# Expert row gather and scatter widened from CAP partitions to all 128, with the index tables padded

A Trainium2 kernel in Tile, reviewed for correctness before it was run.

## The reference

~~~python
import jax, jax.numpy as jnp
from jax import lax
import numpy as np
D_MODEL = 1024
BATCH = 1
SEQ = 512
DEPTH = 1
D_PLE = 256
EPS = 1e-6
GLA_HEADS = 4
GLA_DK = 64
GLA_DV = 128
GLA_LOWRANK = 16
GLA_TAU = 16.0
GLA_CHUNK = 64
GLA_QK = GLA_HEADS * GLA_DK
GLA_V = GLA_HEADS * GLA_DV
CONV_WIDTH = D_MODEL // 2
CONV_K = 3
D_MIX = GLA_V + CONV_WIDTH
IN_SPLIT_SIZES = (GLA_QK, GLA_QK, GLA_V, GLA_V, GLA_LOWRANK, CONV_WIDTH, CONV_WIDTH, CONV_WIDTH)
D_IN = sum(IN_SPLIT_SIZES)
IN_SPLIT_POINTS = tuple(int(c) for c in np.cumsum(IN_SPLIT_SIZES)[:-1])
N_GROUPS = 4
EXPERTS_PER_GROUP = 4
N_EXPERTS = N_GROUPS * EXPERTS_PER_GROUP
TOP_K = 2
D_EXPERT = D_MODEL // 2
kernel_name = "hymba_gla_shortconv_hiermoe_ple"
def rms_norm(x, g):
    xf = x.astype(jnp.float32)
    y = xf * lax.rsqrt(jnp.mean(xf * xf, axis=-1, keepdims=True) + EPS)
    return (y * g.astype(jnp.float32)).astype(x.dtype)
def gla_chunked(q, k, v, log_a):
    q, k, v, log_a = (t.astype(jnp.float32) for t in (q, k, v, log_a))
    b, h, s, dk = q.shape
    dv = v.shape[-1]
    n = s // GLA_CHUNK
    def to_chunks(t):
        return jnp.moveaxis(t.reshape(b, h, n, GLA_CHUNK, t.shape[-1]), 2, 0)
    causal = jnp.tril(jnp.ones((GLA_CHUNK, GLA_CHUNK), dtype=bool))[None, None, :, :, None]
    def step(state, inp):
        qc, kc, vc, ac = inp
        cum = jnp.cumsum(ac, axis=2)
        o_inter = jnp.einsum('bhld,bhde->bhle', qc * jnp.exp(cum), state)
        diff = cum[:, :, :, None, :] - cum[:, :, None, :, :]
        decay = jnp.exp(jnp.where(causal, diff, -jnp.inf))
        scores = jnp.einsum('bhtd,bhsd,bhtsd->bhts', qc, kc, decay)
        o_intra = jnp.einsum('bhts,bhse->bhte', scores, vc)
        last = cum[:, :, -1:, :]
        k_dec = kc * jnp.exp(last - cum)
        new_state = jnp.exp(last[:, :, 0, :])[..., None] * state + jnp.einsum('bhld,bhle->bhde', k_dec, vc)
        return new_state, o_inter + o_intra
    state0 = jnp.zeros((b, h, dk, dv), jnp.float32)
    _, out = lax.scan(step, state0, (to_chunks(q), to_chunks(k), to_chunks(v), to_chunks(log_a)))
    return jnp.moveaxis(out, 0, 2).reshape(b, h, s, dv)
def causal_depthwise_conv(u, w):
    return lax.conv_general_dilated(
        u, w[:, None, :].astype(u.dtype), window_strides=(1,),
        padding=[(CONV_K - 1, 0)], dimension_numbers=('NWC', 'WIO', 'NWC'),
        feature_group_count=u.shape[-1])
def hybrid_mixer(h, w_in, w_gla_gate, b_gla_gate, g_gla_out, w_conv, w_out):
    b, s, _ = h.shape
    proj = h @ w_in
    q, k, v, g, a_low, conv_b, conv_c, conv_u = jnp.split(proj, IN_SPLIT_POINTS, axis=-1)
    def heads(t, d):
        return t.reshape(b, s, GLA_HEADS, d).transpose(0, 2, 1, 3)
    log_a = jax.nn.log_sigmoid((a_low @ w_gla_gate + b_gla_gate).astype(jnp.float32)) / GLA_TAU
    o = gla_chunked(heads(q, GLA_DK) * (GLA_DK ** -0.5), heads(k, GLA_DK),
                    heads(v, GLA_DV), heads(log_a, GLA_DK))
    o = rms_norm(o, g_gla_out).astype(h.dtype)
    y_gla = o.transpose(0, 2, 1, 3).reshape(b, s, GLA_V) * jax.nn.silu(g)
    y_conv = conv_b * causal_depthwise_conv(conv_c * conv_u, w_conv)
    return jnp.concatenate([y_gla, y_conv], axis=-1) @ w_out
def hier_moe(h, w_group, b_group, w_router, b_router, w_gate, w_up, w_down):
    b, s, d = h.shape
    t = h.reshape(b * s, d)
    n_tok = t.shape[0]
    group_logits = (t @ w_group + b_group).astype(jnp.float32)
    group_prob = jax.nn.softmax(group_logits, axis=-1)
    p_grp, g_sel = lax.top_k(group_prob, 1)
    exp_logits = (t @ w_router + b_router).astype(jnp.float32).reshape(n_tok, N_GROUPS, EXPERTS_PER_GROUP)
    in_group = jnp.take_along_axis(exp_logits, g_sel[:, :, None], axis=1)[:, 0]
    top_p, top_i = lax.top_k(jax.nn.softmax(in_group, axis=-1), TOP_K)
    weights = p_grp * top_p / jnp.sum(top_p, axis=-1, keepdims=True)
    expert_id = g_sel * EXPERTS_PER_GROUP + top_i
    combine = jnp.einsum('tke,tk->te', jax.nn.one_hot(expert_id, N_EXPERTS, dtype=jnp.float32), weights).astype(t.dtype)
    y = jnp.zeros_like(t)
    for e in range(N_EXPERTS):
        hid = jax.nn.silu(t @ w_gate[e]) * (t @ w_up[e])
        y = y + combine[:, e:e + 1] * (hid @ w_down[e])
    return y.reshape(b, s, d)
def setup_inputs(seed: int = 0) -> dict:
    key = jax.random.key(seed)
    ks = jax.random.split(key, 24)
    f32 = jnp.float32
    def nrm(k, shape, scale):
        return jax.random.normal(k, shape, f32) * scale
    def gain(k, shape):
        return 1.0 + 0.02 * jax.random.normal(k, shape, f32)
    L = DEPTH
    return {
        "x": nrm(ks[0], (BATCH, SEQ, D_MODEL), 1.0),
        "p": nrm(ks[1], (DEPTH, BATCH, SEQ, D_PLE), 1.0),
        "g_mix": gain(ks[2], (L, D_MODEL)),
        "w_in": nrm(ks[3], (L, D_MODEL, D_IN), D_MODEL ** -0.5),
        "w_gla_gate": nrm(ks[4], (L, GLA_LOWRANK, GLA_QK), GLA_LOWRANK ** -0.5),
        "b_gla_gate": nrm(ks[5], (L, GLA_QK), 0.1),
        "g_gla_out": gain(ks[6], (L, GLA_DV)),
        "w_conv": nrm(ks[7], (L, CONV_K, CONV_WIDTH), CONV_K ** -0.5),
        "w_out": nrm(ks[8], (L, D_MIX, D_MODEL), D_MIX ** -0.5),
        "g_moe": gain(ks[9], (L, D_MODEL)),
        "w_group": nrm(ks[10], (L, D_MODEL, N_GROUPS), D_MODEL ** -0.5),
        "b_group": nrm(ks[11], (L, N_GROUPS), 0.01),
        "w_router": nrm(ks[12], (L, D_MODEL, N_EXPERTS), D_MODEL ** -0.5),
        "b_router": nrm(ks[13], (L, N_EXPERTS), 0.01),
        "w_exp_gate": nrm(ks[14], (L, N_EXPERTS, D_MODEL, D_EXPERT), D_MODEL ** -0.5),
        "w_exp_up": nrm(ks[15], (L, N_EXPERTS, D_MODEL, D_EXPERT), D_MODEL ** -0.5),
        "w_exp_down": nrm(ks[16], (L, N_EXPERTS, D_EXPERT, D_MODEL), D_EXPERT ** -0.5),
        "g_ple": gain(ks[17], (L, D_MODEL)),
        "w_ple_gate": nrm(ks[18], (L, D_MODEL, D_MODEL), D_MODEL ** -0.5),
        "w_ple_proj": nrm(ks[19], (L, D_PLE, D_MODEL), D_PLE ** -0.5),
        "g_final": gain(ks[20], (D_MODEL,)),
    }
def reference(x, p, g_mix, w_in, w_gla_gate, b_gla_gate, g_gla_out, w_conv, w_out,
              g_moe, w_group, b_group, w_router, b_router, w_exp_gate, w_exp_up, w_exp_down,
              g_ple, w_ple_gate, w_ple_proj, g_final):
    for i in range(DEPTH):
        h = rms_norm(x, g_mix[i])
        x = x + hybrid_mixer(h, w_in[i], w_gla_gate[i], b_gla_gate[i], g_gla_out[i], w_conv[i], w_out[i])
        h = rms_norm(x, g_moe[i])
        x = x + hier_moe(h, w_group[i], b_group[i], w_router[i], b_router[i],
                         w_exp_gate[i], w_exp_up[i], w_exp_down[i])
        gate = jax.nn.sigmoid(rms_norm(x, g_ple[i]) @ w_ple_gate[i])
        x = x + gate * (p[i] @ w_ple_proj[i])
    return rms_norm(x, g_final)
_drawn_inputs = setup_inputs
def setup_inputs(seed=0):
    import zlib
    import numpy as np
    out = dict(_drawn_inputs(seed))
    spreads = {}
    factors = {'b_gla_gate': 2.73,
     'g_gla_out': 5.081,
     'g_moe': 3.58,
     'b_group': 4.377,
     'b_router': 8.0,
     'g_ple': 8.0,
     'g_final': 2.952}
    for name, (base, spread) in spreads.items():
        noise = np.random.default_rng([zlib.crc32(name.encode()), seed]).standard_normal(out[name].shape)
        drawn = base * np.exp(spread * noise) if base else spread * noise
        out[name] = __import__('jax').numpy.asarray(drawn.astype(out[name].dtype))
    for name, factor in factors.items():
        out[name] = (out[name] * factor).astype(out[name].dtype)
    return out
~~~

## The kernel before

This version passed the check below.

Parts that the change does not touch are left out, as marked.

~~~python
from contextlib import ExitStack
import concourse.bass as bass
import concourse.tile as tile
from concourse import mybir
from concourse.masks import make_identity
from concourse._compat import with_exitstack
F32 = mybir.dt.float32
F32R = mybir.dt.float32r
BF16 = mybir.dt.bfloat16
I32 = mybir.dt.int32
U8 = mybir.dt.uint8
AF = mybir.ActivationFunctionType
OP = mybir.AluOpType
AX = mybir.AxisListType
PSUM = bass.MemoryType.PSUM
P = 128
S = 512
D = 1024
NT = S // P
NK = D // P
NP = 2
DK = 64
DV = 128
RANK = 16
TAU = 16.0
NE = 16
NG = 4
EPG = 4
DE = 512
DPLE = 256
EPS = 1e-6
OUT_OF_RANGE = 4096.0
CAP = 88
CH = 2112
HALF = 512
REST = (0,) * 8 + (2,) * 4 + (6,) * 4
CAPS = (6,) * 12 + (5,) * 4
# ... lines 38 to 44 left out
class Stream:
# ... lines 46 to 48 left out
    def add_slots(self, pool, n):
        self.free += [(pool, f"raw{i}") for i in range(n)]
        self.load()
    def add(self, src, r0, nk, c0, cn, c1=None, c1n=0, gain=None):
        self.specs.append((src, r0, nk, c0, cn, c1, c1n, gain))
    def slot(self, cols, dt=F32):
        at = self.free.pop(0)
        return at, at[0].tile([P, cols], dt, tag=at[1], name=at[1])
# ... lines 57 to 83 left out
    def split(self, hi=None, lo=None, eng=None, later=False):
        eng = eng or self.nc.vector
        raw, n, w, i, at, gain = self.loaded.pop(0)
        if hi is None:
            hi = self.hl.tile([P, n * w], F32R, tag="hi", name="hi")
            lo = self.hl.tile([P, n * w], F32R, tag="lo", name="lo")
# ... lines 90 to 123 left out
def hymba_layer(ctx, tc, x, p, g_mix, w_in, w_gla_gate, b_gla_gate, g_gla_out, w_conv, w_out,
# ... lines 125 to 131 left out
    def pool(stack, name, bufs, **kw):
        return stack.enter_context(tc.tile_pool(name=name, bufs=bufs, **kw))
# ... lines 134 to 140 left out
    h2d = dram.tile([S, D], F32, name="h2d")
    xd = dram.tile([S + P, D], F32, name="xd")
    def mm_ps(name):
        return ps.tile([P, HALF], F32, tag="mm", name=name)
    def aux_ps(name):
        return psa.tile([P, HALF], F32, tag="aux", name=name)
# ... lines 147 to 150 left out
    W = Stream(nc, hlp, 6)
    def add_columns(src, c0, c1=None, c1n=0, gain=None):
        for i in range(2):
            W.add(src, HALF * i, 4, c0, HALF, c1, c1n, gain if gain is None else gain[:, 4 * i:4 * i + 4])
    xt = [ring.tile([P, 2 * D], F32, tag=f"x{i}", name=f"xs{i}") for i in range(2)]
    def X(t):
        return xt[t // 2][:, (t % 2) * D:(t % 2 + 1) * D]
    ident = consts.tile([P, P], F32, name="ident")
    ones = consts.tile([P, P], F32, name="ones")
    neghalf = consts.tile([P, 1], F32, name="neghalf")
    epst = consts.tile([P, 1], F32, name="epst")
    gmoe = consts.tile([P, D], F32, name="gmoe")
    cst = consts.tile([P, 40], F32, name="cst")
    wr = consts.tile([P, NK, 20], F32, name="wr")
    brt = consts.tile([P, 20], F32, name="brt")
    lg = consts.tile([P, NT, 20], F32, name="lg")
    later = consts.tile([P, 5, 4, 4], U8, name="later")
    ohg = consts.tile([P, NT, NG], F32, name="ohg")
    Aa, Af = (consts.tile([P, NT, NG, EPG], BF16, name=f"A{i}") for i in range(2))
    key = consts.tile([P, NT, NE], F32, name="key")
    iota1 = consts.tile([P, CAP], BF16, name="iota1")
    vals = consts.tile([P, NT, NE, 5], BF16, name="vals")
    onesb = consts.tile([P, P], BF16, name="onesb")
    trib = consts.tile([P, P], BF16, name="trib")
    rtp = pool(ctx, "rtp", 2)
    def make_routing():
        small_i = dict(allow_small_or_imprecise_dtypes=True)
        ge.iota(iota1, pattern=[[1, CAP]], base=1, channel_multiplier=0, **small_i)
        ge.iota(vals[:, :, :, 0], pattern=[[0, NT], [0, NE]], base=0, channel_multiplier=1, **small_i)
        ge.iota(vals[:, :, :, 1], pattern=[[P, NT], [0, NE]], base=-int(OUT_OF_RANGE), channel_multiplier=0, **small_i)
        ge.memset(onesb, 1.0)
        ge.affine_select(trib, onesb, pattern=[[1, P]], compare_op=OP.is_gt, fill=0.0, base=0, channel_multiplier=-1)
# ... lines 183 to 185 left out
    def norm_rows(v, junk, name):
        s2 = small.tile([P, 2], F32, tag="s2", name="s2" + name)
# ... lines 188 to 190 left out
        m = small.tile([P, 1], F32, tag="ms", name="ms" + name)
        ve.scalar_tensor_tensor(m, s2[:, 0:1], EPS, s2[:, 1:2], op0=OP.add, op1=OP.add)
        r = small.tile([P, 1], F32, tag="rstd", name="rs" + name)
        ge.tensor_tensor(r, m, neghalf, op=OP.pow)
# ... lines 195 to 204 left out
    def t2k(name, dt=F32):
        return t2.tile([P, HALF], dt, tag="t2", name=name)
    def txk(name, dt=F32):
        return tx.tile([P, HALF], dt, tag="tx", name=name)
    hTh = hp.tile([P, NK, S], F32R, name="hTh")
    hTl = hp.tile([P, NK, S], F32R, name="hTl")
# ... lines 211 to 220 left out
    rows = mc.tile([P, P], F32, name="rows")
    wg = mc.tile([RANK, 256], F32, name="wg")
# ... lines 223 to 254 left out
    def warm(n, pw):
        for _ in range(n):
            pe.matmul(pw[:, :P], ones, ones, start=True, stop=True)
    pw = mm_ps("pw")
    def fold_gain():
# ... lines 260 to 278 left out
    masks = {b: mc.tile([P, P // 2], U8, name=f"mask{b}") for b in (1, 2, 4, 8, 16, 32, 64)}
    cmask = txk("cmask").rearrange("p (c t) -> p c t", t=P)
    def make_masks():
        mi, mj, mxo, mgt = (txk(f"mi{i}", I32)[:, :P] for i in range(4))
        ge.iota(mi, pattern=[[0, P]], base=0, channel_multiplier=1)
        ge.iota(mj, pattern=[[1, P]], base=0, channel_multiplier=0)
# ... lines 285 to 294 left out
    at_ = [mc.tile([P, RANK], F32, name=f"at{t}") for t in range(NT)]
# ... lines 296 to 379 left out
    def decay1(pr):
        pz = aux_ps(f"pz{pr}")
        pe.matmul(pz, wg[:, tok(pr)], aT, start=True, stop=True)
        ab, m = dc[pr] = txk(f"ab{pr}"), txk(f"m{pr}")
        se.activation(ab, pz, AF.Abs, bias=bgla[:, pr:pr + 1])
        ve.tensor_scalar(m, pz, bgla[:, pr:pr + 1], 0.0, op0=OP.add, op1=OP.min)
    def decay2(pr):
        ab, m = dc[pr]
# ... lines 388 to 390 left out
        cu = t2k(f"cum{pr}")
        ve.tensor_tensor_scan(cu, cmask.rearrange("p c t -> p (c t)"), m, 0.0, op0=OP.mult, op1=OP.add)
        cum.append(cu)
    def a_all():
# ... lines 395 to 400 left out
    two = mc.tile([P, 2], F32, name="two")
# ... lines 402 to 411 left out
    scs = ring.tile([P, 2 * D], F32, tag="raw3", name="scs")
# ... lines 413 to 432 left out
    def lev_mul(b):
        R = qz[lv.index(b) % 2]
# ... lines 435 to 441 left out
    def scores(b, cc):
        R = qz[lv.index(b) % 2]
        pl = aux_ps(f"pl{b}_{cc}").rearrange("p (c h t) -> p c h t", c=2, t=64)
        for i in range(2):
            c = 2 * cc + i
            for pr in range(NP):
                pe.matmul(pl[:, i, 2 * pr:2 * pr + 2, :], fac[b][pr][:, tok(c)], R[pr][:, c], start=True, stop=True)
        for i in range(2):
            n = 64 // b
# ... lines 451 to 457 left out
    def diag(cc):
        pd = aux_ps(f"pdg{cc}")
        for i in range(2):
            for pr in range(NP):
                pe.matmul(pd[:, 4 * i + 2 * pr:4 * i + 2 * pr + 2], qk[pr][:, tok(2 * cc + i)], two, start=True, stop=True)
        for i in range(2):
            ve.tensor_tensor(sc[2 * cc + i], idb, pd[:, 4 * i:4 * i + 4, None].to_broadcast([P, 4, P]), op=OP.mult)
# ... lines 465 to 474 left out
    def state_mul(pr):
        e = qE[pr]
        El.append(mc.tile([P, NT], F32, name=f"el{pr}"))
# ... lines 478 to 480 left out
    Sst = [mc.tile([P, DV], F32, name=f"S{pr}") for pr in range(NP)]
    kdT = {}
    def k_tr(c):
# ... lines 484 to 486 left out
        kdT[c] = mw.tile([P, 256], F32, tag="kdT", name=f"kdT{c}")
        ve.tensor_copy(kdT[c], pk[:, :256])
    to, po_ = [], {}
    def o_mm(c):
        po = po_[c] = [aux_ps(f"po{c}_{hf}") for hf in range(2)]
        for pr in range(NP):
            for hf in range(2):
                h = 2 * pr + hf
                hs = slice(64 * hf, 64 * hf + 64)
                o_ = po[hf][:, tok(pr)]
                pe.matmul(o_, vt[c][:, tok(h)], sc[c][:, h, :], start=True, stop=(c == 0))
                if c:
                    pe.matmul(o_, Sst[pr][hs, :], qE[pr][hs, tok(c)], start=False, stop=True)
        to.append(X(c)[:, half(1)])
        for hf in range(2):
            ve.tensor_copy(to[c][:, 256 * hf:256 * hf + 256], po[hf][:, :256])
    def state(c):
        pd = aux_ps(f"pd{c}")
        for h in range(4):
            hs = slice(64 * (h % 2), 64 * (h % 2) + 64)
            pe.matmul(pd[hs, tok(h // 2)], kdT[c][:, h * DK:(h + 1) * DK], vt[c][:, tok(h)], start=True, stop=True)
        for pr in range(NP):
            ds_ = pd[:, tok(pr)]
            if c == 0:
                ve.tensor_copy(Sst[pr], ds_)
            else:
                ve.scalar_tensor_tensor(Sst[pr], Sst[pr], El[pr][:, c:c + 1], ds_, op0=OP.mult, op1=OP.add)
    osq = {}
    def o_sq(c):
        osq[c] = txk(f"sq{c}")
        se.activation(osq[c], to[c], AF.Square)
    def o_ms(c):
        pm = aux_ps(f"pm{c}")
        pe.matmul(pm, ones, osq[c], start=True, stop=True)
        se.activation(osq[c], pm, AF.Ln, scale=1.0 / DV, bias=epst)
        se.activation(osq[c], osq[c], AF.Exp, scale=-0.5)
# ... lines 523 to 549 left out
    def u_out(i, pj):
        cus.append(mw.tile([P, S + 2], F32, tag="cu", name=f"cu{i}", bufs=4))
        ge.memset(cus[i][:, 0:2], 0.0)
        ve.tensor_mul(cus[i][:, 2:], pj, cT[i])
    def conv(i):
        cu, w_ = cus[i], [wcv[:, j * 4 + i:j * 4 + i + 1] for j in range(3)]
        ve.tensor_scalar(cT[i], cu[:, 2:], w_[2], None, op0=OP.mult)
        ve.scalar_tensor_tensor(cT[i], cu[:, 1:S + 1], w_[1], cT[i], op0=OP.mult, op1=OP.add)
        ve.scalar_tensor_tensor(cT[i], cu[:, 0:S], w_[0], cT[i], op0=OP.mult, op1=OP.add)
    y01, yc23 = {}, {}
    def y_tiles():
        y01["c"] = ring.tile([P, 2 * D], F32R, tag="raw3", name="yc01")
        y01["g"] = ring.tile([P, 2 * D], F32R, tag="raw4", name="yg01")
# ... lines 563 to 601 left out
    W.specs += [lambda: read_p(), lambda: keep(pTt, F32R)]
    W.add(w_ple_proj[0], 0, 2, 0, D)
    add_columns(w_exp_gate[0, 0], 0)
    for e in range(NE):
# ... lines 606 to 610 left out
        for ci in range(2):
            W.add(w_exp_down[0, e], 0, 4, HALF * ci, HALF)
    sy.dma_start(xd[S:], x[:P])
    merged(proj_steps([f"pC{i}" for i in range(4)], c_out), gla[:12])
# ... lines 615 to 677 left out
                pe.matmul(pp, a[k, t], b_, start=(k + n == 0), stop=(k == NK - 1 and n == 2))
        xv = X(t)[:, half(ci)]
        ve.tensor_add(xv, xv, pp)
    x1T, h2, s2m, rs_moe = {}, {}, {}, {}
    def x1_tr(t, i):
        pt = mm_ps(f"px_{t}_{i}")
        for k in range(4):
            pe.transpose(pt[:, tok(k)], X(t)[:, i * HALF + k * P:i * HALF + (k + 1) * P], ident)
        x1T[t, i] = mw.tile([P, HALF], F32, tag="cu", name=f"x1T{t}{i}", bufs=4)
        se.copy(x1T[t, i], pt)
    def square0(t):
        h2[t] = h2[0] if t == 3 else [t2k(f"h2_{t}_{i}") for i in range(2)]
        s2m[t] = small.tile([P, 2], F32, tag="s2", name=f"s2moe{t}")
        se.activation(h2[t][0], X(t)[:, half(0)], AF.Square, scale=D ** -0.5, accum_out=s2m[t][:, 0:1])
    def square1(t):
        v = X(t)[:, half(1)]
        ve.scalar_tensor_tensor(h2[t][1], v, 1.0 / D, v, op0=OP.mult, op1=OP.mult, accum_out=s2m[t][:, 1:2])
        m = small.tile([P, 1], F32, tag="ms", name=f"msmoe{t}")
        ve.scalar_tensor_tensor(m, s2m[t][:, 0:1], EPS, s2m[t][:, 1:2], op0=OP.add, op1=OP.add)
        rs_moe[t] = small.tile([P, 1], F32, tag="rstd", name=f"rsmoe{t}")
        ge.tensor_tensor(rs_moe[t], m, neghalf, op=OP.pow)
    def norm_moe(t):
        for i in range(2):
            ve.scalar_tensor_tensor(h2[t][i], X(t)[:, half(i)], rs_moe[t], gmoe[:, half(i)],
                                    op0=OP.mult, op1=OP.mult)
            sy.dma_start(h2d[tok(t), half(i)], h2[t][i])
    plog = {}
    def logits(t, ks=range(NK)):
        if 0 in ks:
            plog[t] = mm_ps(f"plog{t}")
        pl = plog[t]
        for k in ks:
            pe.matmul(pl[:, :20], x1T[t, k // 4][:, tok(k % 4)], wr[:, k, :], start=(k == 0), stop=(k == NK - 1))
        if NK - 1 in ks:
            ve.scalar_tensor_tensor(lg[:, t, :], pl[:, :20], rs_moe[t], brt, op0=OP.mult, op1=OP.add)
    def route(t):
        lv_ = lg[:, t, :].rearrange("p (s j) -> p s j", j=4)
        one, two = lv_[:, :, :, None].to_broadcast([P, 5, 4, 4]), lv_[:, :, None, :].to_broadcast([P, 5, 4, 4])
        gt = rtp.tile([P, 5, 4, 4], F32, tag="gt", name=f"gt{t}")
        geq = rtp.tile([P, 5, 4, 4], F32, tag="geq", name=f"geq{t}")
        ve.tensor_tensor(gt, one, two, op=OP.is_gt)
        ve.tensor_tensor(geq, one, two, op=OP.is_ge)
        ve.copy_predicated(gt, later, geq)
        won = rtp.tile([P, 5, 4], F32, tag="won", name=f"won{t}")
        ve.tensor_reduce(won, gt, axis=AX.X, op=OP.add)
        og = ohg[:, t, :]
        ve.tensor_scalar(og, won[:, 0, :], 3.5, None, op0=OP.is_gt)
        ogb = og[:, :, None].to_broadcast([P, NG, EPG])
        ve.scalar_tensor_tensor(Aa[:, t], won[:, 1:5, :], 2.5, ogb, op0=OP.is_gt, op1=OP.mult)
        ve.scalar_tensor_tensor(Af[:, t], won[:, 1:5, :], 3.5, ogb, op0=OP.is_gt, op1=OP.mult)
    def rank(t):
        pr_ = mm_ps(f"prank{t}")
        av = Aa.rearrange("p t g e -> p t (g e)")
        for u in range(t + 1):
            pe.matmul(pr_[:, :NE], trib if u == t else onesb, av[:, u], start=(u == 0), stop=(u == t))
        ve.scalar_tensor_tensor(key[:, t], pr_[:, :NE], 1.0, av[:, t], op0=OP.add, op1=OP.mult)
        for e in range(2):
            ve.tensor_scalar(oh01[e][:, t, :], iota1, key[:, t, e:e + 1], None, op0=OP.is_equal)
    oh01 = [rtp.tile([P, NT, CAP], BF16, name=f"oh{i}", bufs=1) for i in range(2)]
    toki = rtp.tile([CAP, NE], I32, name="toki", bufs=1)
    rowi = rtp.tile([CAP, NE], I32, name="rowi", bufs=1)
    sw = rtp.tile([CAP, NE], F32, name="sw", bufs=1)
    pslot = rtp.tile([P, 1], F32, name="pslot", bufs=1)
    ge.iota(pslot, pattern=[[0, 1]], base=S, channel_multiplier=1, allow_small_or_imprecise_dtypes=True)
    def slots(e, oh, vals, toki, rowi, sw, name, c0=0, c1=5, fill=False):
        pi = aux_ps(f"pslot{name}_{c0}")
        for t in range(NT):
            pe.matmul(pi[:CAP, c0:c1], oh[:, t, :], vals[:, t, e, c0:c1], start=(t == 0), stop=(t == NT - 1))
        if c0 == 0:
            sv = small.tile([CAP, 1], F32, tag="sv", name="sv" + name)
            ve.tensor_reduce(sv, pi[:CAP, 0:2], axis=AX.X, op=OP.add)
            if fill:
                ve.tensor_scalar(toki[:, e:e + 1], sv, OUT_OF_RANGE, S - 1.0, op0=OP.add, op1=OP.min)
            else:
                ve.tensor_scalar(toki[:, e:e + 1], sv, OUT_OF_RANGE, None, op0=OP.add)
            ve.tensor_scalar(rowi[:, e:e + 1], sv, OUT_OF_RANGE, pslot[:CAP], op0=OP.add, op1=OP.min)
        if c1 == 5:
            ve.tensor_reduce(sw[:, e:e + 1], pi[:CAP, 2:5], axis=AX.X, op=OP.add)
    cmaxi = rtp.tile([P, 1], I32, name="cmaxi", bufs=1)
    cw = [rtp.tile([P, NT], F32, name=f"cw{i}", bufs=1) for i in range(2)]
    def fullest():
        cmax = rtp.tile([P, 1], F32, name="cmax", bufs=1)
        ve.tensor_reduce(cmax, pcnt[:, :NE], axis=AX.X, op=OP.max)
        ve.tensor_copy(cmaxi, cmax)
    wt = []
    sec = rtp.tile([P, NT, NE], BF16, name="sec", bufs=1)
    def weights():
        gl, el = lg[:, :, 0:4], lg[:, :, 4:20]
        gm = rtp.tile([P, NT], F32, name="gm", bufs=1)
        ve.tensor_reduce(gm, gl, axis=AX.X, op=OP.max)
        d_ = rtp.tile([P, NT, 4], F32, name="d_", bufs=1)
        ve.tensor_tensor(d_, gl, gm[:, :, None].to_broadcast([P, NT, 4]), op=OP.subtract)
        se.activation(d_, d_, AF.Exp)
        m = [rtp.tile([P, NT], F32, name=f"m{i}", bufs=1) for i in range(2)]
        wt.extend((d_, m))
        wt.append(rtp.tile([P, 5, 4, 4], F32, tag="gt", name="c_").rearrange("p a b c -> p (a b c)")[:, :NT * NE].rearrange("p (t e) -> p t e", t=NT))
        s_ = rtp.tile([P, 5, 4, 4], F32, tag="geq", name="s_").rearrange("p a b c -> p (a b c)")[:, :NT * NE].rearrange("p (t e) -> p t e", t=NT)
        wt.append(s_)
        for m_, a_ in zip(m, (Af.rearrange("p t g e -> p t (g e)"), sec)):
            ve.tensor_tensor(s_, el, a_, op=OP.mult)
            ve.tensor_reduce(m_, s_, axis=AX.X, op=OP.add)
        ve.tensor_sub(m[1], m[1], m[0])
        se.activation(m[1], m[1], AF.Exp)
    def weights2():
        d_, m, c_, s_ = wt
        z_ = rtp.tile([P, NT], F32, name="z_", bufs=1)
        ve.tensor_reduce(z_, d_, axis=AX.X, op=OP.add)
        ve.scalar_tensor_tensor(z_, m[1], 1.0, z_, op0=OP.add, op1=OP.mult)
        ve.reciprocal(cw[0], z_)
        ve.tensor_mul(cw[1], cw[0], m[1])
        for d2, a_, c2 in ((c_, Af.rearrange("p t g e -> p t (g e)"), cw[0]), (s_, sec, cw[1])):
            ve.tensor_tensor(d2, a_, c2[:, :, None].to_broadcast([P, NT, NE]), op=OP.mult)
        ve.tensor_tensor(c_, c_, s_, op=OP.add)
        for j in range(2, 5):
            ve.tensor_copy(vals[:, :, :, j], c_)
            if j < 4:
                ve.tensor_tensor(c_, c_, vals[:, :, :, j], op=OP.subtract)
    pps = [mm_ps(f"wo{t}_0") for t in range(NT)]
    for k in range(NK):
        if k % 2 == 0:
            wo.extend(W.take())
        wh, wl = wo[k]
        for t in range(NT):
            for n, (a, b_) in enumerate(((yTh, wh), (yTh, wl), (yTl, wh))):
                pe.matmul(pps[t], a[k, t], b_, start=(k + n == 0), stop=(k == NK - 1 and n == 2))
        if k % 2:
            W.done()
            W.pump()
    for t in range(NT):
        xv = X(t)[:, half(0)]
        ve.tensor_add(xv, xv, pps[t])
    for t in range(NT):
        at = {1: lambda: (square0(t), x1_tr(t, 0))}
        if t:
            at[2] = lambda: (square1(t - 1), x1_tr(t - 1, 1))
# ... lines 813 to 828 left out
    W.done(4)
    lo0 = W.split(later=True)
    x1_tr(t, 1)
    square1(t)
    lo0()
    ple(0)
    norm_moe(t)
    for u in range(2, NT):
        sy.dma_start(xd[tok(u)], X(u))
    logits(t, range(4, NK))
    lo1 = W.split(later=True)
    ple(1)
    ple_out(0)
    ple(2)
    route(t)
    ple_out(1)
    rank(t)
    ve.tensor_tensor(sec, Aa.rearrange("p t g e -> p t (g e)"), Af.rearrange("p t g e -> p t (g e)"),
                     op=OP.subtract)
    ple_out(2)
    for e in range(2):
        slots(e, oh01[e], vals, toki, rowi, sw, f"{e}", 0, 2, fill=True)
    pcnt = mm_ps("pcnt")
    for t in range(NT):
        pe.matmul(pcnt[:, :NE], onesb, Aa.rearrange("p t g e -> p t (g e)")[:, t], start=(t == 0), stop=(t == NT - 1))
    fullest()
    lo2 = W.split(later=True)
    lo1()
    mx.close()
    mo = pool(ctx, "mo", 1, reuse_waits="tile")
    rt = pool(ctx, "rt", 1, reuse_waits="tile")
    moe = ctx.enter_context(ExitStack())
    ohp = pool(moe, "ohp", 2, reuse_waits="tile")
    w2 = pool(moe, "w2", 3, reuse_waits="tile")
    xe = [mo.tile([P, D], F32, name=f"xe{i}") for i in range(2)]
    ye = [mo.tile([P, D], F32, name=f"ye{i}") for i in range(2)]
    def w2k(name, dt=F32):
        return w2.tile([P, HALF], dt, tag="w2", name=name)
    def one_hot(e, key, name, eng=ve):
        oh = ohp.tile([P, NT, CAP], BF16, tag="oh", name="oh" + name)
        for t in range(NT):
            eng.tensor_scalar(oh[:, t, :], iota1, key[:, t, e:e + 1], None, op0=OP.is_equal)
        return oh
    def gather(x_, idx):
        ge.indirect_dma_start(out=x_, out_offset=None, in_=h2d,
                              in_offset=bass.IndirectOffsetOnAxis(ap=idx, axis=0),
                              bounds_check=S - 1, oob_is_err=False)
    def col(t_, e):
        return t_[:, e:e + 1]
    def split_T(pt, name, n):
        hh, hl = (w2.tile([P, HALF if n > CAP else 4 * CAP], F32R, tag="xT", name=name + c_, bufs=10) for c_ in "hl")
        se.copy(hh[:, :4 * n], pt[:, :4 * n])
        ve.tensor_sub(hl[:, :4 * n], pt[:, :4 * n], hh[:, :4 * n].bitcast(F32))
        return [(hh[:, k * n:(k + 1) * n], hl[:, k * n:(k + 1) * n]) for k in range(4)]
    def transposed(src, name, n=CAP):
        pt = aux_ps("pt_" + name)
        for k in range(4):
            pe.transpose(pt[:, k * n:(k + 1) * n], src[:n, tok(k)], ident[:n, :n])
        return split_T(pt, name, n)
    for e in range(2):
        gather(xe[e][:CAP], col(toki, e))
    W.free += [(ring, f"x{i}") for i in range(2)]
    W.load()
    for i in range(3, 6):
        ple(i)
    weights()
    for i in range(3, 6):
        ple_out(i)
    se.preload_act_table_set("silu_and_others")
    lo2()
    xT = transposed(xe[0][:, half(0)], "xT0a") + transposed(xe[0][:, half(1)], "xT0b")
    for i in range(6, 8):
        ple(i)
        ple_out(i)
    weights2()
    def mm3(dst, xT, ws, k0, nk):
        for i, (wh, wl) in enumerate(ws):
            k = k0 + i
            xh, xl = xT[k]
            for n, (a, b_) in enumerate(((xh, wh), (xh, wl), (xl, wh))):
                pe.matmul(dst, a, b_, start=(k + n == 0), stop=(k == nk - 1 and n == 2))
    def stream_mm(dst, xT, nk, then=(), ahead=True):
        then = dict(then)
        for h in range(nk // 2):
            mm3(dst, xT, W.take(), 2 * h, nk)
            W.done()
            if h in then:
                then[h]()
            if ahead:
                W.pump()
    def scatter(y_, idx):
        ge.indirect_dma_start(out=xd, out_offset=bass.IndirectOffsetOnAxis(ap=idx, axis=0), in_=y_, in_offset=None,
                              bounds_check=S + P - 1, oob_is_err=True, compute_op=OP.add)
    done = {0, 1}
    xTs, hTs, sgs, pgs, pus = {0: xT}, {}, {}, {}, {}
    def silu(e):
        sgs[e] = w2k(f"sg{e}")
        se.activation(sgs[e][:CAP], pgs[e][:CAP], AF.Silu)
    def x_tr(e, i):
        if e < NE:
            xTs.setdefault(e, []).extend(transposed(xe[e % 2][:, half(i)], f"xT{e}_{i}"))
    def slots_oh(e):
        if e < NE and e not in oh:
            oh[e] = one_hot(e, key, f"{e}")
    def slots_mm(e):
        if e < NE and e not in done:
            done.add(e)
            slots(e, oh[e], vals, toki, rowi, sw, f"{e}")
    def rows_of(e):
        if e < NE:
            gather(xe[e % 2][:CAP], col(toki, e))
    def times_up(e):
        ve.tensor_mul(sgs[e][:CAP], sgs[e][:CAP], pus[e][:CAP])
    def h_tr(e):
        hTs[e] = transposed(sgs[e], f"hT{e}")
    def overflow(free_x):
        many = nc.values_load(cmaxi[0:1, 0:1], min_val=0, max_val=S)
        with tc.If(many > CAP, preferred_fallthrough_block=False):
            with tc.For_i(0, NE, 1) as ei:
                ke = rt.tile([P, NT], F32, name="ke")
                ve.tensor_copy(ke, key[:, :, bass.ds(ei, 1)].rearrange("p t o -> p (t o)"))
                va_ = rt.tile([P, NT, 5], BF16, name="va_")
                ve.tensor_copy(va_, vals[:, :, bass.ds(ei, 1), :].rearrange("p t o c -> p t (o c)"))
                def product(dst, xT, w, c0, wks):
                    rows_ = w[0, bass.ds(ei, 1)].rearrange("o r c -> (o r) c")
                    for k in range(xT.shape[-1] // CAP):
                        wk = wks[k % len(wks)]
                        sy.dma_start(wk, rows_[k * P:(k + 1) * P, c0:c0 + HALF])
                        pe.matmul(dst, xT[:, k * CAP:(k + 1) * CAP], wk, start=(k == 0),
                                  stop=(k == xT.shape[-1] // CAP - 1))
                def turned(dst, src):
                    pt = aux_ps("pt_v")
                    for k in range(4):
                        pe.transpose(pt[:, k * CAP:(k + 1) * CAP], src[:, tok(k)], ident[:CAP, :CAP])
                    ve.tensor_copy(dst, pt[:, :4 * CAP])
                xr, xv, hv, yv = xe[free_x], ye[0][:, :8 * CAP], ye[0][:, :4 * CAP], ye[1][:CAP]
                sv, wa, wb = xr[:CAP, :HALF], xr[:, HALF:], ye[0][:, HALF:]
                for rep in range(1, -(-S // CAP)):
                    kb = rt.tile([P, NT], F32, name="kb")
                    ve.tensor_scalar(kb, ke, float(-CAP * rep), None, op0=OP.add)
                    tk, rw = rt.tile([CAP, 1], I32, name="tk"), rt.tile([CAP, 1], I32, name="rw")
                    wv = rt.tile([CAP, 1], F32, name="wv")
                    slots(0, one_hot(0, kb[:, :, None], f"v{rep}"), va_[:, :, None, :], tk, rw, wv, f"v{rep}")
                    ge.memset(xr, 0.0)
                    gather(xr[:CAP], tk)
                    for i in range(2):
                        turned(xv[:, 4 * CAP * i:4 * CAP * (i + 1)], xr[:CAP, half(i)])
                    pgv, puv = mm_ps("pgv"), mm_ps("puv")
                    product(pgv[:CAP], xv, w_exp_gate, 0, [wa])
                    product(puv[:CAP], xv, w_exp_up, 0, [wa])
                    se.activation(sv, pgv[:CAP], AF.Silu)
                    ve.tensor_mul(sv, sv, puv[:CAP])
                    turned(hv, sv)
                    for ci in range(2):
                        pdv = mm_ps("pdv")
                        product(pdv[:CAP], hv, w_exp_down, HALF * ci, [wa, wb])
                        ve.tensor_scalar(yv[:, half(ci)], pdv[:CAP], wv, None, op0=OP.mult)
                    scatter(yv, rw)
    ohT = rt.tile([CAP, S], F32R, name="ohT")
    cwl = rt.tile([P, NT], F32, name="cwl")
    ohl = []
    def last_one_hot():
        ohl.append(w2.tile([P, 4 * CAP], F32, tag="xT", name="ohl", bufs=10))
        for t in range(NT):
            ve.tensor_scalar(ohl[0][:, t * CAP:(t + 1) * CAP], iota1, key[:, t, NE - 1:NE], None, op0=OP.is_equal)
    def last_one_hot_tr():
        pt = aux_ps("pt_ohl")
        for t in range(NT):
            pe.transpose(pt[:CAP, tok(t)], ohl[0][:, t * CAP:(t + 1) * CAP], ident)
        se.copy(ohT, pt[:CAP])
        a0, a1 = Af[:, :, NG - 1, EPG - 1], sec[:, :, NE - 1]
        c0 = rt.tile([P, NT], F32, name="cwl0")
        ve.tensor_mul(c0, cw[0], a0)
        ve.tensor_mul(cwl, cw[1], a1)
        ve.tensor_add(cwl, cwl, c0)
    def last_y(pd, ci):
        yh, yl = (yslot[0][1][:CAP, (2 * ci + i) * HALF:(2 * ci + i + 1) * HALF] for i in range(2))
        se.copy(yh, pd[:CAP])
        ylast.append((yh, yl))
        return lambda: ve.tensor_sub(yl, pd[:CAP], yh.bitcast(F32))
    def last_add(t, ci):
        pz = aux_ps(f"pz{t}_{ci}")
        for n, y_ in enumerate(ylast[ci]):
            pe.matmul(pz, ohT[:, tok(t)], y_, start=(n == 0), stop=(n == 1))
        x_ = X(t)[:, half(ci)]
        ve.scalar_tensor_tensor(x_, pz, cwl[:, t:t + 1], x_, op0=OP.mult, op1=OP.add)
    def read_x(t):
        if t % 2 == 0:
            xt[t // 2] = W.slot(2 * D)[1]
        sy.dma_start(X(t), xd[tok(t)])
    yslot = []
    ylast = []
    pgs[0] = mm_ps("pg0")
    W.pump(1)
    stream_mm(pgs[0][:CAP], xTs[0], NK, {3: lambda: silu(0)})
    for e in range(2):
        slots(e, oh01[e], vals, toki, rowi, sw, f"{e}", 2, 5)
    overflow(0)
    oh = {2: one_hot(2, key, "2", ve)}
    for e in range(NE - 1):
        W.rest, W.cap = REST[e], CAPS[e]
        pus[e] = mm_ps(f"pu{e}")
        if e == 0:
            then = {0: lambda: (slots_mm(2), rows_of(2), slots_oh(3)), 1: lambda: x_tr(1, 0), 2: lambda: x_tr(1, 1),
                    3: lambda: (times_up(0), slots_mm(3), rows_of(3), slots_oh(4))}
        else:
            then = {3: lambda: (times_up(e), slots_oh(e + 4))}
        stream_mm(pus[e][:CAP], xTs[e], NK, then)
        pgs[e + 1] = mm_ps(f"pg{e + 1}")
        then = {1: lambda: h_tr(e), 3: lambda: silu(e + 1)}
        if e == NE - 2:
            then[3] = lambda: (silu(e + 1), se.preload_act_table_set("sigmoid_and_others"))
        stream_mm(pgs[e + 1][:CAP], xTs[e + 1], NK, then)
        for ci in range(2):
            pd = mm_ps(f"pd{e}_{ci}")
            y_ = ye[e % 2][:CAP, half(ci)]
            if ci == 0:
                first = last_one_hot if e == NE - 4 else lambda: slots_mm(e + 4)
                then = {0: first, 1: lambda: se.activation(y_, pd[:CAP], AF.Copy, scale=sw[:, e:e + 1])}
            else:
                then = {0: lambda: (x_tr(e + 2, 0), last_one_hot_tr() if e == NE - 4 else None),
                        1: lambda: (se.activation(y_, pd[:CAP], AF.Copy, scale=sw[:, e:e + 1]), x_tr(e + 2, 1), rows_of(e + 4))}
            stream_mm(pd[:CAP], hTs[e], 4, then, ahead=(e < NE - 2 or ci == 0))
        scatter(ye[e % 2][:CAP], col(rowi, e))
    e = NE - 1
    W.rest = 0
    W.cap = 6
    W.free += W.held
    W.held = []
    add_columns(w_ple_gate[0], 0, gain=cst[:, 31:39])
    W.specs[1:1] = [lambda: keep(yslot, F32R), lambda: read_x(0), lambda: read_x(1)]
    add_columns(w_ple_gate[0], HALF, gain=cst[:, 31:39])
    W.specs += [lambda: keep(hilo, F32R), lambda: keep(hilo, F32R), lambda: read_x(2), lambda: read_x(3)]
    W.specs.append(lambda: bcast(gmoe, g_final, D, sy))
    W.load()
    W.pump(2)
    pus[e] = mm_ps(f"pu{e}")
    stream_mm(pus[e][:CAP], xTs[e], NK, {3: lambda: times_up(e)}, ahead=False)
    W.pump(1)
    h_tr(e)
    W.pump(2)
    wq = [[], []]
    pds = [mm_ps(f"pd{e}_{ci}") for ci in range(2)]
    for ci in range(2):
        for h in range(2):
            mm3(pds[ci][:CAP], hTs[e], W.take(), 2 * h, 4)
        W.done(2)
    moe.close()
    f2 = pool(ctx, "f2", 11, reuse_waits="tile")
    def f2k(name, dt=F32):
        return f2.tile([P, HALF], dt, tag="f2", name=name)
    x2T, rp = {}, {}
    def x2_tr(t, ci, later=False):
        pt = aux_ps(f"px2_{t}_{ci}")
        for k in range(4):
            pe.transpose(pt[:, tok(k)], X(t)[:, ci * HALF + k * P:ci * HALF + (k + 1) * P], ident)
        hh, hl = f2k(f"x2h{t}_{ci}", F32R), f2k(f"x2l{t}_{ci}", F32R)
        se.copy(hh, pt)
        x2T.setdefault(t, []).extend((hh[:, tok(k)], hl[:, tok(k)]) for k in range(4))
        if later:
            return lambda: ve.tensor_sub(hl, pt, hh.bitcast(F32))
        ve.tensor_sub(hl, pt, hh.bitcast(F32))
    def norm_gate(t):
        junk = [(xe + ye)[t][:, half(i)] for i in range(2)]
        rp[t] = norm_rows(X(t)[:, :], junk, f"ple{t}")
    def gate(t, ci, at=()):
        at = dict(at)
        pg = mm_ps(f"pgate{t}_{ci}")
        for k in range(NK):
            if k in at:
                at[k]()
            mm3(pg, [None] * k + x2T[t][k:], wq[ci][k:k + 1], k, NK)
        sg = f2k(f"gate{t}_{ci}")
        se.activation(sg, pg, AF.Sigmoid, scale=rp[t])
        ve.tensor_mul(sg, sg, prj_[t, ci])
        x_ = X(t)[:, half(ci)]
        ve.tensor_add(x_, x_, sg)
    def final(t):
        j_ = (xe + ye)[t]
        r = norm_rows(X(t)[:, :], [j_[:, half(i)] for i in range(2)], f"fin{t}")
        for i in range(2):
            ve.scalar_tensor_tensor(j_[:, half(i)], X(t)[:, half(i)], r, gmoe[:, half(i)], op0=OP.mult, op1=OP.mult)
            sy.dma_start(out[tok(t), half(i)], j_[:, half(i)])
    wlo = [W.split(later=True)]
    ylo = last_y(pds[0], 0)
    wlo.append(W.split(later=True))
    wlo[0]()
    ylo()
    last_add(0, 0)
    ylo = last_y(pds[1], 1)
    x2lo = x2_tr(0, 0, later=True)
    ylo()
    x2lo()
# ... lines 1122 to 1125 left out
    def second():
        lo = x2_tr(0, 1, later=True)
        wlo = [W.split(later=True) for _ in range(2)]
        lo()
        for lo_ in wlo:
# ... lines 1131 to 1161 left out
    sq = small.tile([P, 4], F32, tag="sq", name="sq", bufs=1)
    xg, j_ = (xe + ye)[t - 1], (xe + ye)[t]
    def weighted(i):
        c = cols[i]
# ... lines 1166 to 1184 left out
    m = small.tile([P, 1], F32, tag="ms", name="ms_last")
    ve.scalar_tensor_tensor(m, sq[:, 2:3], EPS, sq[:, 3:4], op0=OP.add, op1=OP.add)
    r = small.tile([P, 1], F32, tag="rstd", name="rs_last")
    ge.tensor_tensor(r, m, neghalf, op=OP.pow)
# ... lines 1189 to 1193 left out
_INS = ['x', 'p', 'g_mix', 'w_in', 'w_gla_gate', 'b_gla_gate', 'g_gla_out', 'w_conv', 'w_out', 'g_moe', 'w_group',
        'b_group', 'w_router', 'b_router', 'w_exp_gate', 'w_exp_up', 'w_exp_down', 'g_ple', 'w_ple_gate',
        'w_ple_proj', 'g_final']
_OUTS = [((1, 512, 1024), 'float32')]
def kernel(**inputs):
    import numpy as _np
    import concourse.bacc as _bacc
    from concourse.bass_utils import run_bass_kernel_spmd as _run
    nc = _bacc.Bacc("TRN2", target_bir_lowering=False, num_devices=1)
    arrays, args = {}, []
    for name in _INS:
        a = _np.ascontiguousarray(inputs[name])
        arrays[f"in_{name}_dram"] = a
        args.append(nc.dram_tensor(f"in_{name}_dram", a.shape, mybir.dt.from_np(a.dtype), kind="ExternalInput").ap())
    for i, (shape, dtype) in enumerate(_OUTS):
        dt = mybir.dt.from_np(_np.dtype(dtype))
        args.append(nc.dram_tensor(f"out_{i}_dram", shape, dt, kind="ExternalOutput").ap())
# ... lines 1211 to 1215 left out
~~~

## The change

The indirect DMAs that fetch each expert's token rows and add its results back are widened from 88 partitions to the full 128, a shape that divides evenly over the 16 DMA engines. The index tables `toki` and `rowi` get 128 rows and are preset to `OUT_OF_RANGE`, so the 40 padding rows fall outside the bounds check and are skipped. `slots` still fills the first CAP rows, and the scatter now skips out-of-range rows as the gather already did.

~~~diff
--- before.py
+++ after.py
@@ -733,10 +733,12 @@
         ve.scalar_tensor_tensor(key[:, t], pr_[:, :NE], 1.0, av[:, t], op0=OP.add, op1=OP.mult)
         for e in range(2):
             ve.tensor_scalar(oh01[e][:, t, :], iota1, key[:, t, e:e + 1], None, op0=OP.is_equal)
     oh01 = [rtp.tile([P, NT, CAP], BF16, name=f"oh{i}", bufs=1) for i in range(2)]
-    toki = rtp.tile([CAP, NE], I32, name="toki", bufs=1)
-    rowi = rtp.tile([CAP, NE], I32, name="rowi", bufs=1)
+    toki = rtp.tile([P, NE], I32, name="toki", bufs=1)
+    rowi = rtp.tile([P, NE], I32, name="rowi", bufs=1)
+    for i_ in (toki, rowi):
+        ge.memset(i_, int(OUT_OF_RANGE))
     sw = rtp.tile([CAP, NE], F32, name="sw", bufs=1)
     pslot = rtp.tile([P, 1], F32, name="pslot", bufs=1)
     ge.iota(pslot, pattern=[[0, 1]], base=S, channel_multiplier=1, allow_small_or_imprecise_dtypes=True)
     def slots(e, oh, vals, toki, rowi, sw, name, c0=0, c1=5, fill=False):
@@ -746,12 +748,12 @@
         if c0 == 0:
             sv = small.tile([CAP, 1], F32, tag="sv", name="sv" + name)
             ve.tensor_reduce(sv, pi[:CAP, 0:2], axis=AX.X, op=OP.add)
             if fill:
-                ve.tensor_scalar(toki[:, e:e + 1], sv, OUT_OF_RANGE, S - 1.0, op0=OP.add, op1=OP.min)
+                ve.tensor_scalar(toki[:CAP, e:e + 1], sv, OUT_OF_RANGE, S - 1.0, op0=OP.add, op1=OP.min)
             else:
-                ve.tensor_scalar(toki[:, e:e + 1], sv, OUT_OF_RANGE, None, op0=OP.add)
-            ve.tensor_scalar(rowi[:, e:e + 1], sv, OUT_OF_RANGE, pslot[:CAP], op0=OP.add, op1=OP.min)
+                ve.tensor_scalar(toki[:CAP, e:e + 1], sv, OUT_OF_RANGE, None, op0=OP.add)
+            ve.tensor_scalar(rowi[:CAP, e:e + 1], sv, OUT_OF_RANGE, pslot[:CAP], op0=OP.add, op1=OP.min)
         if c1 == 5:
             ve.tensor_reduce(sw[:, e:e + 1], pi[:CAP, 2:5], axis=AX.X, op=OP.add)
     cmaxi = rtp.tile([P, 1], I32, name="cmaxi", bufs=1)
     cw = [rtp.tile([P, NT], F32, name=f"cw{i}", bufs=1) for i in range(2)]
@@ -885,9 +887,9 @@
         for k in range(4):
             pe.transpose(pt[:, k * n:(k + 1) * n], src[:n, tok(k)], ident[:n, :n])
         return split_T(pt, name, n)
     for e in range(2):
-        gather(xe[e][:CAP], col(toki, e))
+        gather(xe[e], col(toki, e))
     W.free += [(ring, f"x{i}") for i in range(2)]
     W.load()
     for i in range(3, 6):
         ple(i)
@@ -917,9 +919,9 @@
             if ahead:
                 W.pump()
     def scatter(y_, idx):
         ge.indirect_dma_start(out=xd, out_offset=bass.IndirectOffsetOnAxis(ap=idx, axis=0), in_=y_, in_offset=None,
-                              bounds_check=S + P - 1, oob_is_err=True, compute_op=OP.add)
+                              bounds_check=S + P - 1, oob_is_err=False, compute_op=OP.add)
     done = {0, 1}
     xTs, hTs, sgs, pgs, pus = {0: xT}, {}, {}, {}, {}
     def silu(e):
         sgs[e] = w2k(f"sg{e}")
@@ -935,9 +937,9 @@
             done.add(e)
             slots(e, oh[e], vals, toki, rowi, sw, f"{e}")
     def rows_of(e):
         if e < NE:
-            gather(xe[e % 2][:CAP], col(toki, e))
+            gather(xe[e % 2], col(toki, e))
     def times_up(e):
         ve.tensor_mul(sgs[e][:CAP], sgs[e][:CAP], pus[e][:CAP])
     def h_tr(e):
         hTs[e] = transposed(sgs[e], f"hT{e}")
@@ -1048,9 +1050,9 @@
             else:
                 then = {0: lambda: (x_tr(e + 2, 0), last_one_hot_tr() if e == NE - 4 else None),
                         1: lambda: (se.activation(y_, pd[:CAP], AF.Copy, scale=sw[:, e:e + 1]), x_tr(e + 2, 1), rows_of(e + 4))}
             stream_mm(pd[:CAP], hTs[e], 4, then, ahead=(e < NE - 2 or ci == 0))
-        scatter(ye[e % 2][:CAP], col(rowi, e))
+        scatter(ye[e % 2], col(rowi, e))
     e = NE - 1
     W.rest = 0
     W.cap = 6
     W.free += W.held
~~~

## The check

The check is the build for the chip, then a run in the instruction-level simulator with its race detector on. The run must end, and the outputs must be finite and agree with the reference within bounds. The ways it can end:

A. it passes
B. a data race: two accesses to the same memory (SBUF, PSUM or DRAM) that nothing orders, a PSUM bank conflict among them
C. a semaphore race: a wait that different increments can meet, or an increment or clear that is not ordered with a wait and can change what the wait sees
D. deadlock or hang: instructions wait on each other for ever, whether the build finds the cycle, the simulator stops, or the run times out
E. NaN or inf turns up in an output or on the way
F. wrong values: finite, but they differ from the reference by more than the check allows
G. a read of memory that was never written or still holds another tile's data, or an access out of bounds
H. the build refuses the kernel: no space, an operand or instruction that the hardware rules do not allow, or a check of the builder such as low-precision accumulation
I. the chip stops the program with an error

## The review, before the run

**Index tables.** `ge.memset(i_, int(OUT_OF_RANGE))` is issued where the tables are made, before any `slots` call. Later writes go to `toki[:CAP, e:e + 1]` and `rowi[:CAP, e:e + 1]`. Both are accesses to Tile tiles, so the write-after-write from GpSimd to VectorE is ordered. Rows 88..127 hold 4096 for every expert. Each DMA reads one column while `slots` writes other columns, as before. Bytes per partition do not change, so SBUF space does not change.

**Overflow path.** `tk` and `rw` are `[CAP, 1]`, and `toki[:CAP, 0:1]` is legal on them. The calls `gather(xr[:CAP], tk)` and `scatter(yv, rw)` keep 88 rows on both sides. This path is safe.

**Gather bounds.** The gather uses `bounds_check=S - 1, oob_is_err=False`. Index 4096 exceeds 511, so the row is skipped. Empty slots of experts 2 and up already produced 4096 in the version that passed, so the skip works in this direction.

**Gather destination.** The gather moves no data into rows 88..127 of `xe`. Every read of the gathered rows is cut off: `transposed` takes `src[:n, tok(k)]` with n = CAP. The late uses of `xe` as scratch write before they read. For experts 0 and 1, `fill=True` still fills all 88 rows. This is safe.

**Scatter bounds.** Rows 0..87 hold either a token or `S + slot`, at most 599, which is inside `bounds_check=S + P - 1` = 639. The pad rows hold 4096 and are to be dropped now that `oob_is_err=False`. The dump rows of `xd` are initialised by `sy.dma_start(xd[S:], x[:P])`. Token indices within one expert are unique, and dump rows are unique per slot.

**Scatter source, the least trusted place.** The call is now `scatter(ye[e % 2], col(rowi, e))`, so its input operand is all 128 partitions of `ye`. The only writer on the normal path is `se.activation(y_, pd[:CAP], AF.Copy, scale=sw[:, e:e + 1])` with `y_ = ye[e % 2][:CAP, half(ci)]`, up to the last scatter. The two halves cover 88 × 1024 elements. The other 40 × 1024 elements are never written before the first scatter.

No memset covers them. The overflow block can write all partitions of `ye[0]`, but only inside the `If`. It never writes `ye[1]` beyond `ye[1][:CAP]`.

Those bytes are not fresh either. `mo` is opened just after `mx.close()`, with `reuse_waits="tile"`, so `ye` probably lies where the mixer's tiles were. Rows 88..127 then still belong to an earlier tile. If the space was never used, they hold NaN.

The padding is given out-of-range destinations, but nothing makes its source readable. If the simulator fetches or checks the whole source operand before dropping rows by index, it refuses the read at expert 0's scatter. If it drops rows first, nothing bad reaches `xd` and the kernel passes. The gather gives no evidence here, because its skipped side is a write.

**Ordering.** The scatter waits on both ACT writes of `ye`, and the next writer of that `ye` waits on the scatter. Accumulating scatters share the `xd` tile and are ordered as before. No semaphore is written by hand. PSUM use does not change, so no bank hazard is added.

**Numerics.** Values for the 88 live rows are unchanged. Wrong values would need a pad row to land in `xd`, and index 4096 prevents that.

**Build.** A GpSimd memset of an int32 tile and a 128-row index column are ordinary. Passing a tile without slicing is already done for `h2d` and `xd`.

Chances: A 0.34, B 0.02, C 0.01, D 0.01, E 0.07, F 0.02, G 0.49, H 0.03, I 0.01.

Forecast: G

## The result

The version read memory that it had not written, or went out of bounds.

~~~text
RuntimeError: Attempt to read data for sbuf tensor ye0_2309 (id: 289) accessed memory that's potentially conflicting with
  - cu1_1251 (line 551, id: 153)
  - cu2_1257 (line 551, id: 154)
  - kdT2_1338 (line 487, id: 164)
  - x1T30_2113 (line 686, 
~~~

## The repair

A later version passed the same check. Against the failing version:

~~~diff
--- before.py
+++ after.py
@@ -858,18 +858,20 @@
     lo1()
     mx.close()
     mo = pool(ctx, "mo", 1, reuse_waits="tile")
     rt = pool(ctx, "rt", 1, reuse_waits="tile")
     moe = ctx.enter_context(ExitStack())
     ohp = pool(moe, "ohp", 2, reuse_waits="tile")
     w2 = pool(moe, "w2", 3, reuse_waits="tile")
     xe = [mo.tile([P, D], F32, name=f"xe{i}") for i in range(2)]
     ye = [mo.tile([P, D], F32, name=f"ye{i}") for i in range(2)]
+    for y_ in ye:
+        ge.memset(y_[64:], 0.0)
     def w2k(name, dt=F32):
         return w2.tile([P, HALF], dt, tag="w2", name=name)
     def one_hot(e, key, name, eng=ve):
         oh = ohp.tile([P, NT, CAP], BF16, tag="oh", name="oh" + name)
         for t in range(NT):
             eng.tensor_scalar(oh[:, t, :], iota1, key[:, t, e:e + 1], None, op0=OP.is_equal)
         return oh
     def gather(x_, idx):
         ge.indirect_dma_start(out=x_, out_offset=None, in_=h2d,
~~~

## Why

**Cause.** The change widened both operands of the expert scatter, from `scatter(ye[e % 2][:CAP], col(rowi, e))` to `scatter(ye[e % 2], col(rowi, e))`. Inside `scatter`, `ye` is passed as `in_=y_`, so it is the side that is read. CAP is 88, so the scatter now reads 128 rows of `ye`.

The producer was not widened. On the normal path, up to the last scatter, `ye` is written only by `se.activation(y_, pd[:CAP], AF.Copy, scale=sw[:, e:e + 1])`, where `y_ = ye[e % 2][:CAP, half(ci)]`. The two values of `ci` fill 88 × 1024 elements. Rows 88 to 127, another 40 × 1024, have no writer there. The `If` block of `overflow(0)` can fill parts of `ye[0]`, but it is conditional.

**How the message arises.** `mo` is opened right after `mx.close()`, so it can take over space that earlier tiles held. The message lists such tiles under `ye0`:
- `cu1` and `cu2` come from `u_out`.
- `kdT2` comes from `k_tr`.
- `x1T30` comes from `x1_tr(3, 0)`.

All four are allocated from `mw` with P partitions, so they also held rows 88 to 127. The ACT copies took over rows 0 to 87 only. `ye[0]` serves the even experts, and in code order the first scatter to read it is expert 0's. That scatter reads rows still belonging to the earlier tiles, and the read is refused.

The padding indices did not prevent this. Rows 88 to 127 of `rowi` hold 4096, above `bounds_check=S + P - 1` = 639. With `oob_is_err=False` this drops the destination row, but the source row is still subject to the read check.

**Repair.** The lines that remove the fault are `for y_ in ye:` and `ge.memset(y_[64:], 0.0)`. They give rows 64 to 127 of both `ye` tiles a writer before any scatter. Tile orders that write after the old tiles' release and before the scatter. Rows 64 to 87 are then overwritten by the ACT copies for each expert that is scattered. Rows 88 to 127 stay zero on the normal path up to the last scatter, since `ye` is allocated once and those copies touch only `[:CAP]`. If the overflow block runs, it may put other written data there.

This is a cure: the source operand is now fully defined. The zeros do not affect the result, because their destinations are out of range. The diff has no other functional line. The widened gather needed none, because the skipped rows of `xe` are on its write side and are never read before other code writes them.

**Not settled.** The message is cut off and does not show the reading instruction. The scatter is inferred from its being the only read of `ye` that the change widened. Why the memset starts at 64 rather than 88 is not shown. Whether the widening makes the DMAs faster is not shown either.

## On a chip

Probably only the checker objects: the stale rows are finite leftovers or arbitrary bits, and index 4096 against a bound of 639 should keep them out of `xd`. This rests on the kernel's code alone; nothing was run on a chip.

## The review in hindsight

The review was right. The deciding step was to treat the widened scatter's `in_` operand separately from its index: "The only writer on the normal path is `se.activation(y_, pd[:CAP], AF.Copy, scale=sw[:, e:e + 1])`". From there it counted 40 × 1024 elements with no writer. It then went on to what lay underneath, saying that after `mx.close()` the rows probably "still belong to an earlier tile". The visible part of the message names four tiles from `mw` under `ye0`.

It also kept the gather apart from the scatter: "The gather gives no evidence here, because its skipped side is a write." The repaired version passes with `xe` left unfilled, which bears this out.

The main open question was whether out-of-range rows are dropped before the source is checked, and the 0.34 left on A reflects it. No code line could settle that; the run did.

## What to carry to other kernels

When a DMA is widened with padding rows, check each operand by itself: in a scatter, an out-of-range index with `oob_is_err=False` drops the write, but the source rows must still have been written. Compare the partition range of every producer with that of the widened reader. A pool opened after another is closed can sit on the old tiles' bytes, so a partly written tile may still carry another tile's data. The repair here was one memset of the padding per tile at allocation; check also whether a later write, or a new tile in the same slot, disturbs it.
